# A change to a kernel

A Trainium2 kernel in raw Bass. Each change is traced through the code before it is run; then its result is given, and at the end why.

## The inputs

From the reference program:

~~~python
D_MODEL = 1024
BATCH = 1
SEQ = 1024
DEPTH = 2
GRID_W = 64
CTX_LEN = 256
HEAD_DIM = 64
ROPE_THETA = 10000.0
EPS = 1e-6
ATTN_SCALE = HEAD_DIM ** -0.5
Q_BLOCK = 128
ATT_WIDTH = D_MODEL // 2
ATT_HEADS = ATT_WIDTH // HEAD_DIM
ATT_KV_HEADS = ATT_HEADS // 4
ATT_GROUP = ATT_HEADS // ATT_KV_HEADS
ATT_KV_WIDTH = ATT_KV_HEADS * HEAD_DIM
POOL_WINDOWS = (2, 4, 8, 16)
POOL_WIDTH = D_MODEL // 4
POOL_GROUP_DIM = POOL_WIDTH // len(POOL_WINDOWS)
NA_WIDTH = D_MODEL // 4
NA_HEADS = NA_WIDTH // HEAD_DIM
NA_KH_MAX = 8
NA_KW = 16
MIX_WIDTH = ATT_WIDTH + POOL_WIDTH + NA_WIDTH
IN_SPLITS = (ATT_WIDTH, ATT_KV_WIDTH, ATT_KV_WIDTH, ATT_WIDTH,
             POOL_WIDTH, POOL_WIDTH,
             NA_WIDTH, NA_WIDTH, NA_WIDTH, NA_WIDTH)
IN_OFFSETS = tuple(int(o) for o in np.cumsum((0,) + IN_SPLITS))
IN_WIDTH = IN_OFFSETS[-1]
SPLIT_POINTS = IN_OFFSETS[1:-1]
DEPTH_2 = 1
CHUNK = 64
PLE_DIM = 256
FOX_HEADS = 8
FOX_HEAD_DIM = 64
RWKV_HEADS = 8
DECAY_LORA = 64
def setup_inputs(seed=0):
    out = dict(first_inputs(seed))
    for name, value in second_inputs(seed + 1).items():
        if name != "x":
            out[name + "_2"] = value
    return out
def setup_inputs(seed=0):
    import zlib
    import numpy as np
    out = dict(_drawn_inputs(seed))
    spreads = {}
    factors = {'att_q_gain': 8.0,
     'att_k_gain': 8.0,
     'pool_scale': 3.705,
     'na_q_gain': 8.0,
     'na_k_gain': 8.0,
     'na_rpb': 8.0,
     'k_k_2': 3.84,
     'gn_g_2': 4.255,
     'gn_b_2': 22.029,
     'g_ple_2': 200.0,
     'g_ffn_2': 3.304,
     'conv_b_2': 3.218,
     'p_2': 8.0,
     'w_ple_gate_2': 8.0,
     'w_ple_up_2': 8.0}
    for name, (base, spread) in spreads.items():
        noise = np.random.default_rng([zlib.crc32(name.encode()), seed]).standard_normal(out[name].shape)
        drawn = base * np.exp(spread * noise) if base else spread * noise
        out[name] = __import__('jax').numpy.asarray(drawn.astype(out[name].dtype))
    for name, factor in factors.items():
        out[name] = (out[name] * factor).astype(out[name].dtype)
    return out
~~~

## The kernel

This version passes the check below. Parts that the changes do not touch are left out, as marked.

~~~python
from contextlib import ExitStack
import concourse.bass as bass
import numpy as np
from concourse import mybir
ACT = mybir.ActivationFunctionType
ALU = mybir.AluOpType
AX_X = mybir.AxisListType.X
F32 = mybir.dt.float32
F32R = mybir.dt.float32r
P = 128
D = 1024
KD = D // P
SEQ = 1024
CTX = 256
TOK = SEQ + CTX
HD = 64
GRID_W = 64
# ... lines 18 to 28 left out
CHUNK = 64
D_FF = 2816
FF_TILES = D_FF // P
FOX_TILES = 4
# ... lines 33 to 37 left out
LEVELS = 6
GN_EPS = 64e-5
DECAY_RATE = float(np.exp(-0.5))
def constants():
# ... lines 42 to 67 left out
    i, tt = np.arange(P)[:, None] % CHUNK, np.arange(CHUNK)[None]
# ... lines 69 to 77 left out
    for part in (0, C_LOW):
# ... lines 79 to 94 left out
class Counter:
    def __init__(self, eng, sem):
        self.eng, self.sem, self.n = eng, sem, 0
# ... lines 98 to 101 left out
class Program:
    def __init__(self, nc, ins, out, stack):
        self.nc, self.ins, self.out, self.stack = nc, ins, out, stack
        self.acc = stack.enter_context(nc.psum_tensor("acc", [P, 2, 3 * BANK], F32))
        self.aux = stack.enter_context(nc.psum_tensor("aux", [P, 2, BANK], F32))
        self.names = 0
        self.semaphores = []
# ... lines 109 to 118 stand in the diff
        self.names += 1
        self.semaphores.append(self.nc.alloc_semaphore(f"{name}_{self.names}"))
        return self.semaphores[-1]
# ... lines 122 to 126 left out
    for _ in range(times):
        pg.nc.tensor.matmul(bank[:, 0:P], pg.dense[:], pg.dense[:], start=True, stop=True)
def weight_tiles(w, col0=0):
    return lambda t: w[bass.ds(t + col0 // P, 1)].rearrange("t p k n -> p (t k) n")
# ... lines 131 to 138 left out
def full(ap):
    return ap.bitcast(F32)
class Weights:
    def __init__(self, pg, st, nk, ahead=None):
        self.ahead = ahead is not None
        if ahead:
            self.raw, self.hi, self.lo = ahead.raw, ahead.hi, ahead.lo
        else:
            self.raw = pg.sbuf(st, "weights", [P, 2, nk, P])
            self.hi, self.lo = pg.pair(st, "weights", [P, 2, nk, P])
        self.ones = pg.ones[:].to_broadcast([P, nk * P]).rearrange("p (k n) -> p k n", n=P)
        self.loaded = [pg.sem("weights_loaded") for _ in range(2)]
        self.rounded, self.parted = pg.sem("weights_rounded"), pg.sem("weights_parted")
        self.first_rounded = pg.sem("first_weights_rounded")
# ... lines 153 to 161 stand in the diff
        self.hi, self.lo = pg.pair(st, "weights", [P, 2, nk, P], side)
    def begin(self):
        self.loaded = [self.pg.sem("ahead_loaded") for _ in range(2)]
        self.rounded, self.parted = self.pg.sem("ahead_rounded"), self.pg.sem("ahead_parted")
        self.extra_loaded = self.pg.sem("ahead_extra")
    def fetch(self, queue):
        for b in range(2):
            queue.dma_start(self.raw[:, b], self.tiles(b)).then_inc(self.loaded[b], 16)
        for dst, src in self.extra:
            queue.dma_start(dst, src).then_inc(self.extra_loaded, 16)
        if self.extra:
            queue.wait_ge(self.extra_loaded, 16 * len(self.extra))
    def high(self, act, b):
        act.wait_ge(self.loaded[b], 16)
        self.pg.nc.scalar.copy(self.hi[:, b], self.raw[:, b]).then_inc(self.rounded, 1)
    def low(self, pool, b):
        pool.wait_ge(self.rounded, b + 1)
        self.pg.nc.gpsimd.tensor_tensor(self.lo[:, b], self.raw[:, b], full(self.hi[:, b]), ALU.subtract).then_inc(self.parted, 1)
# ... lines 180 to 195 left out
def part_first(nc, dve, w):
# ... lines 197 to 203 left out
    for j, (b, ks, loaded, parted) in enumerate(pieces):
        dve.wait_ge(loaded, 16)
        nc.vector.tensor_copy(w.hi[:, b, ks], w.raw[:, b, ks]).then_inc(w.first_rounded, 1)
        dve.wait_ge(w.first_rounded, j + 1)
        nc.vector.tensor_tensor(w.lo[:, b, ks], w.raw[:, b, ks], full(w.hi[:, b, ks]), ALU.subtract).then_inc(parted, 1)
def first_weights_high(nc, act, w):
    if w.ahead:
        return
    for b, halves in ((0, (w.half_loaded, w.loaded[0])), (1, (w.loaded[1],))):
        for half in halves:
            act.wait_ge(half, 16)
        nc.scalar.copy(w.hi[:, b], w.raw[:, b]).then_inc(w.first_rounded, 1)
def first_weights_low(nc, pool, w):
# ... lines 217 to 220 left out
    for b in range(2):
        pool.wait_ge(w.first_rounded, b + 1)
        nc.gpsimd.tensor_tensor(w.lo[:, b], w.raw[:, b], full(w.hi[:, b]), ALU.subtract).then_inc(w.parted, 1)
def part_weights(nc, pool, w, acc_ready, n):
# ... lines 225 to 227 left out
    with pool.Fori(1, n // 2) as i:
        for b in range(2):
# ... lines 230 to 233 left out
            nc.gpsimd.tensor_tensor(w.lo[:, b], w.raw[:, b], full(w.hi[:, b]), ALU.subtract).then_inc(w.parted, 1)
def multiply(pg, pe, w, rhs, acc, chunks, nk, acc_ready, acc_free, n, turns=1, maker=None, beside=None):
# ... lines 236 to 238 left out
        hi, lo = rhs[b] if turns == 2 else rhs
# ... lines 240 to 264 left out
        for c0, cn in chunks:
# ... lines 266 to 297 left out
def gemm_store(pg, w_of, n, rhs, z, chunks, nk=KD, func=None, loads=()):
# ... lines 299 to 328 left out
def gemm_residual(pg, cn, w_of, n, rhs, x, parts, nk, store=None, squares=None, maker_in=None, beside_in=None, x_source=None, ahead=None, following=None, late=False):
# ... lines 330 to 332 left out
    with ExitStack() as st:
        w = Weights(pg, st, nk, ahead)
        maker = maker_in(st) if maker_in else None
# ... lines 336 to 345 left out
        with nc.Block() as block:
# ... lines 347 to 392 left out
            def _(dve):
# ... lines 394 to 404 left out
                for t in range(n):
# ... lines 406 to 410 left out
                    for c0, cn, scale in parts:
                        tile = x[:, t, c0:c0 + cn]
                        up = nc.vector.scalar_tensor_tensor(tile, pg.acc[:, t % 2, c0:c0 + cn], 1.0 if scale is None else scale(t), tile,
# ... lines 414 to 457 left out
class Norm:
    def __init__(self, pg, cn, x, h, gain, u, rstd_all):
        self.pg, self.cn, self.x, self.h, self.gain, self.u, self.rstd_all = pg, cn, x, h, gain, u, rstd_all
        self.spread = pg.sem("x_spread")
        self.kept, self.scaled, self.rounded = pg.sem("x_rstd"), pg.sem("x_scaled"), pg.sem("x_rounded")
        self.even_parted, self.odd_parted = pg.sem("even_parted"), pg.sem("odd_parted")
# ... lines 464 to 473 left out
        nc, pg = self.pg.nc, self.pg
# ... lines 475 to 480 left out
        nc, pg = self.pg.nc, self.pg
        hi, lo = self.h
# ... lines 483 to 488 left out
    def gpsimd(self, pool):
        hi, lo = self.h
        for k in range(1, KD, 2):
            pool.wait_ge(self.rounded, k + 1)
            self.pg.nc.gpsimd.tensor_tensor(lo[:, k, :], self.u[1], full(hi[:, k, :]), ALU.subtract).then_inc(self.odd_parted, 1)
    def vector(self, dve):
        nc = self.pg.nc
        hi, lo = self.h
# ... lines 497 to 507 left out
def part_tiles(pg, tiles, dst, loads=()):
    nc = pg.nc
    hi, lo = dst
    rounded, parted = pg.sem("rounded"), pg.sem("parted")
# ... lines 512 to 530 left out
def head_norm(pg, cn, jobs, width, rope):
    nc, I = pg.nc, pg.ins
# ... lines 533 to 535 left out
    with ExitStack() as st:
# ... lines 537 to 545 left out
        with nc.Block() as block:
# ... lines 547 to 589 left out
            def _(dve):
                dve.wait_ge(rms_ready, 1)
                nc.vector.reciprocal(rstd[:], rstd[:]).then_inc(inverted, 1)
                def scale(j):
                    z, gain = jobs[j]
# ... lines 595 to 597 left out
                def turn(j):
                    z, gain = jobs[j]
# ... lines 600 to 623 left out
class Pair:
    def __init__(self, q, maxima, blocks, v, k=None, keys=None, bias=None):
        self.q, self.k, self.keys, self.maxima, self.blocks, self.v, self.bias = q, k, keys, maxima, blocks, v, bias
def pair_attention(pg, cn, pairs, q_cols, totals, ring, first_idle, beside=None, mask=None, parts=None):
# ... lines 628 to 634 left out
        for q0, qn, tiles in pair.blocks:
# ... lines 636 to 699 left out
    with ExitStack() as st:
        qs, q2 = (pg.sbuf(st, k, [P, 2, 2, q_cols], F32R) for k in ("q_both_parts", "q_and_shift"))
        if own_keys:
            ks, k2 = (pg.sbuf(st, k, [P, 2, 2, SEQ], F32R) for k in ("k_twice", "k_rest_and_one"))
# ... lines 704 to 714 left out
        out_copied, summed, inverted = pg.sem("out_copied"), pg.sem("summed"), pg.sem("inverted")
        spread, divided = pg.sem("spread"), pg.sem("divided")
        first_copied, part_rounded, parted = pg.sem("first_copied"), pg.sem("part_rounded"), pg.sem("parted")
# ... lines 718 to 910 left out
                def add(e):
                    dve.wait_ge(exp_done, per_exp * (e + 1))
                    if dve_before[e]:
                        former = max(d for d in dve_adds if d < e)
                        dve.wait_ge(pool_added, pool_before[former + 1])
                    nc.vector.tensor_tensor(beside, probs[:, (e - 1) % ring], probs[:, e % ring], ALU.add).then_inc(dve_added, 1)
# ... lines 917 to 983 left out
    nc, I = pg.nc, pg.ins
# ... lines 985 to 1100 left out
def neighbour_attention(pg, cn, units, v_of, pooling_in, ahead):
# ... lines 1102 to 1104 left out
    groups, by_dve, by_act, before = [], [], [], [0]
    for i, (p, qb, pieces, bias, tiles) in enumerate(units):
# ... lines 1107 to 1202 left out
                def copy(t):
                    i, hh, first, m = groups[t]
                    dve.wait_ge(turned, t + 1)
                    if i >= 2:
                        dve.wait_ge(out_ready, i - 1)
                    nc.vector.tensor_copy(probs_t[:, i % 2, hh, first:first + m], banks[t % 3][:, 0:m * P].rearrange("p (a n) -> p a n", n=P)).then_inc(dve_copied, 1)
# ... lines 1209 to 1233 left out
                def copy(t):
                    i, hh, first, m = groups[t]
                    act.wait_ge(turned, t + 1)
                    if i >= 2:
                        act.wait_ge(out_ready, i - 1)
                    nc.scalar.copy(probs_t[:, i % 2, hh, first:first + m], banks[t % 3][:, 0:m * P].rearrange("p (a n) -> p a n", n=P)).then_inc(act_copied, 1)
# ... lines 1240 to 1271 left out
class Modulation:
    def __init__(self, pg, cn, rows, l, mod, given, groups, slots, banks):
        self.pg, self.cn, self.rows, self.l, self.mod, self.groups, self.slots, self.banks = pg, cn, rows, l, mod, groups, slots, banks
        self.act_c, bias, gain, self.gains = given
        self.bias, self.gain = bias[:, l], gain[:, l]
        self.loaded = [pg.sem("weights_loaded") for _ in slots]
        self.acc_ready, self.copied, self.turned, self.added = pg.sem("mod_ready"), pg.sem("row_copied"), pg.sem("rows_turned"), pg.sem("mod_added")
        self.own = pg.sem("gains_made")
    def fetch(self, queue, i):
        n = len(self.slots)
        if i >= n:
            queue.wait_ge(self.acc_ready, i - n + 1)
        first = 4 * self.groups[i]
        tiles = self.pg.ins["w_mod"][self.l, first:first + 4].rearrange("t p k n -> p t k n")
        queue.dma_start(self.slots[i % n], tiles).then_inc(self.loaded[i % n], 16)
# ... lines 1287 to 1302 left out
    def add(self, dve, i):
        dve.wait_ge(self.turned, i + 1)
        first = 4 * self.groups[i]
        turned = self.banks[i % 2][:, P:2 * P].rearrange("p (c r) -> p c r", r=32)[:, :, 0:2]
        self.pg.nc.vector.tensor_tensor(self.mod[:, first:first + 4, :], turned, self.bias[:, first:first + 4].unsqueeze(2).to_broadcast([P, 4, 2]),
                                        ALU.add).then_inc(self.added, 1)
# ... lines 1309 to 1314 left out
def opening(pg, cn, x, scratch, mod, given, cond, weights):
    nc, I = pg.nc, pg.ins
    act_c, bias, gain, gains = given
    total, squares, _, rstd_all = scratch
    raw, w_hi, w_lo = weights
# ... lines 1320 to 1410 left out
    def __init__(self, pg, st, l, z, out, parts):
        self.pg, self.l, self.z, self.out = pg, l, z, out
        self.parts, first = [], POOL_PAD
        for s0, n in parts:
            self.parts.append((s0, n, first))
            first += n + POOL_PAD
        self.end = first - POOL_PAD
        self.chunks = [(tile, c0, cw) for tile in range(2) for c0, cw in (BOTH if len(parts) == 2 else MAIN)]
        self.inv = pg.sbuf(st, "inv_count", [P, 2, TOK])
        self.wts = pg.sbuf(st, "pool_w", [P, 2, P])
        self.scale = pg.sbuf(st, "pool_scale", [P, 2])
        self.pad = [pg.sbuf(st, "padded", [P, 2, self.end + POOL_PAD]) for _ in range(2)]
        self.loaded, self.own, self.cleared, self.pooled = pg.sem("pool_loaded"), pg.sem("pool_step"), pg.sem("weights_cleared"), pg.sem("pooled")
        self.plan = [("clear", 0, 0), ("clear", 1, 0)]
        for tile in range(2):
            self.plan += [("copy", tile, part) for part in range(len(parts))]
            self.plan += [("level", tile, level) for level in range(2 * tile + 2)]
            self.plan += [("mean", tile, part) for part in range(len(parts))]
            self.plan += [("less", tile, part) for part in range(len(parts))]
    def sync(self, sp):
        I, l = self.pg.ins, self.l
# ... lines 1432 to 1480 left out
    nc, I = pg.nc, pg.ins
    last = l == DEPTH - 1
    narrow = MAIN if last else BOTH
    tiles = [(t, mix[:, t], narrow if t < 4 else BOTH) for t in range(6)]
# ... lines 1485 to 1496 left out
        gain = (0 if j < 4 else 1) if j < 6 else (2 if j < 8 else 3)
# ... lines 1498 to 1529 left out
        raw, w_hi, w_lo = weights
        gains = pg.sbuf(st, "gains", [P, 4])
        ones = pg.ones[:].to_broadcast([P, KD * P]).rearrange("p (k n) -> p k n", n=P)
        hi, lo = h
# ... lines 1534 to 1536 left out
        rounded, parted, small = pg.sem("weights_rounded"), pg.sem("weights_parted"), pg.sem("operands_loaded")
# ... lines 1538 to 1553 left out
                def fetch(j):
                    sp.dma_start(raw[:, j % 2], I["w_in"][l, tiles[j][0]]).then_inc(loaded[j % 2], 16)
# ... lines 1556 to 1724 left out
    def __init__(self, pg, tiles, dst, gate, gates_dram, loads):
        self.pg, self.tiles, self.h, self.gates_dram, self.loads = pg, tiles, dst, gates_dram, loads
        self.n, self.gate, self.ring = len(tiles), gate, gate.shape[1]
        self.gate_loaded = [pg.sem("gate_loaded") for _ in range(self.ring)]
        self.loaded, self.gated, self.rounded = pg.sem("operands_loaded"), pg.sem("gated"), pg.sem("rounded")
        self.even_parted, self.odd_parted = pg.sem("even_parted"), pg.sem("odd_parted")
# ... lines 1731 to 1752 left out
        hi, lo = self.h
# ... lines 1754 to 1756 left out
    def gpsimd(self, pool):
        hi, lo = self.h
        for k in range(1, self.n, 2):
            cols = slice(0, self.tiles[k].shape[-1])
            pool.wait_ge(self.rounded, k + 1)
            self.pg.nc.gpsimd.tensor_tensor(lo[:, k, cols], self.tiles[k], full(hi[:, k, cols]), ALU.subtract).then_inc(self.odd_parted, 1)
    def vector(self, dve):
        hi, lo = self.h
# ... lines 1765 to 1771 left out
def first_block(pg, cn, x_dram, arena, after):
    nc, I = pg.nc, pg.ins
    gates_dram = nc.dram_tensor("mixer_gates", (P, KD, TOK), F32, kind="Internal").ap()
    with ExitStack() as both:
# ... lines 1776 to 1795 left out
        for l in range(DEPTH):
# ... lines 1797 to 1806 left out
            with early, ExitStack() as feats:
# ... lines 1808 to 1815 left out
                squares = [arena[:, b * width:(b + 1) * width] for b in range(3)]
# ... lines 1817 to 1820 left out
def mixers(pg, cn, l, mix, na, pool_z, tables, gates_in, early):
# ... lines 1822 to 1839 left out
        pair_attention(pg, cn, [query_pair(p) for p in range(4)], SEQ + q_ctx * P, [by_head(5), total[:]], 4, 12 if last else 4, by_head(4))
    pg.end_section()
    ahead = Ahead(pg, early, KD, weight_tiles(pg.ins["w_out"][l]))
# ... lines 1843 to 1865 left out
def gemm_gated_residual(pg, w_gate, w_up, p, rhs, x, store, maker_in):
    nc = pg.nc
    nk, n = KD + 2, KD
# ... lines 1869 to 1873 left out
        maker = maker_in([gate[:, 0], gate[:, 1]], rstd_all[:])
# ... lines 1875 to 1969 left out
def gemm_merge(pg, w_rwkv, w_fox, y, gates_dram, merged, ahead):
    nc = pg.nc
    hi, lo = merged
    nk = FOX_TILES
    with ExitStack() as st:
# ... lines 1975 to 1979 left out
        summed, rounded, merged_parted = pg.sem("summed"), pg.sem("rounded"), pg.sem("merged_parted")
# ... lines 1981 to 2046 left out
        pair_attention(pg, cn, [forgetting_pair(p) for p in range(FOX_TILES)], SEQ,
                       [k[:, 0, :].rearrange("p (h n) -> p h n", h=2), total[:]], 3, 24, mask=causal[:, 1, :], parts=parts)
def branches(pg, cn, x, x_store, ahead, names, cols, ops, tail, end_decay, minus_c, drams):
    nc, I = pg.nc, pg.ins
# ... lines 2051 to 2107 left out
    part = lambda t, c: ops[:, t, c * BANK:(c + 1) * BANK]
    shift_index = lambda s: s - slot_of(first_shifted, 0)
    extra = [pg.acc[:, b, 2 * BANK:3 * BANK] for b in range(2)]
    with ExitStack() as st:
        hi, lo = pg.pair(st, "h", [P, KD, SEQ])
        raw_w = pg.sbuf(st, "weights", [P, 2, KD, P])
        pairs = [(ahead.hi, ahead.lo), pg.pair(st, "weights", [P, 2, KD, P])]
        w_hi, w_lo = pairs[1]
# ... lines 2116 to 2120 left out
        raw = pg.sbuf(st, "raw", [P, 1 + SEQ])
# ... lines 2122 to 2127 left out
        squares, last_square = tile(0), tile(2)
        logit, soft, c_sum = (temps[0:H, i:i + 2].rearrange("p a n -> p (a n)") for i in (4, 2, 0))
        loaded = [pg.sem("weights_loaded") for _ in range(2)]
        rounded, parted, small = pg.sem("weights_rounded"), pg.sem("weights_parted"), pg.sem("operands_loaded")
# ... lines 2132 to 2148 left out
        logs_ready, summed, sums_turned, c_stored = pg.sem("logs_ready"), pg.sem("summed"), pg.sem("sums_turned"), pg.sem("c_stored")
        minus_kept = pg.sem("minus_kept")
        def product(out, j, k, c):
            b, at = j % 2, slice(c * BANK, (c + 1) * BANK)
            high, low = pairs[j >= 2]
# ... lines 2154 to 2162 left out
        with nc.Block() as block:
            @block.sync
            def _(sp):
                def fetch(j):
                    sp.dma_start(raw_w[:, j % 2], I[kinds[j][1]][kinds[j][2]]).then_inc(loaded[j % 2], 16)
# ... lines 2168 to 2415 left out
            def _(dve):
                step = Counter(dve, own)
                tt, stt = nc.vector.tensor_tensor, nc.vector.scalar_tensor_tensor
# ... lines 2419 to 2520 left out
def rwkv_scan(pg, cn, z, a_in, b_in, end_decay, tail):
    nc, I = pg.nc, pg.ins
# ... lines 2523 to 2546 left out
    for t, s, _ in order:
# ... lines 2548 to 2558 left out
    with ExitStack() as st:
# ... lines 2560 to 2589 left out
        with nc.Block() as block:
# ... lines 2591 to 2730 left out
            def _(dve):
                step = Counter(dve, own)
                tt = nc.vector.tensor_tensor
# ... lines 2734 to 2737 left out
                def inner(t, s):
# ... lines 2739 to 2754 left out
                    else:
                        kind, j = s
                        if kind == "n":
                            before = across(eye) if j == 0 else four(inv[:, (j - 1) % 2])
                            op = tt(four(inv[:, j % 2]), before, heads, ALU.add)
                        else:
                            before = across(eye) if j == 0 else four(inv_t[:, (j - 1) % 2])
# ... lines 2762 to 2815 left out
            def _(pool):
                pool.wait_ge(loaded, 16)
                across = lambda i: masks[:, 3 + i, :].unsqueeze(1).to_broadcast([P, H, CHUNK])
                def transposed(t, j):
                    if j >= 2 or t >= 2:
                        before = (t, j - 2) if j >= 2 else (t - 2, LEVELS - 2 - (LEVELS - 2 - j) % 2)
                        pool.wait_ge(made, inner_at[before[0], ("g", before[1]) if before[1] else ("nt", 0)] + 1)
                    nc.gpsimd.tensor_tensor(levels_t[:, t % 2, j % 2], ab_t[:, t % 2], across(j), ALU.mult).then_inc(level_t_ready, 1)
                def straight(t, j):
                    if j >= 2 or t >= 2:
                        before = (t, j - 2) if j >= 2 else (t - 2, LEVELS - 1 - (LEVELS - 1 - j) % 2)
# ... lines 2827 to 2835 left out
def rwkv_finish(pg, cn, z, cols, y, bonus_dram, parts, loads, minus_row, causal, c_parts):
    nc, I = pg.nc, pg.ins
    hi, lo = parts
    per_tile = SEQ // P
    with ExitStack() as st:
# ... lines 2841 to 2854 left out
        with nc.Block() as block:
# ... lines 2856 to 2931 left out
            def _(dve):
                tt, stt = nc.vector.tensor_tensor, nc.vector.scalar_tensor_tensor
                nc.vector.memset(eps[:], GN_EPS).then_inc(eps_made, 1)
                def low(p):
                    dve.wait_ge(y_rounded, p + 1)
                    tt(lo[:, p, :], bonus[:, p, :], full(hi[:, p, :]), ALU.subtract).then_inc(y_parted, 1)
                for p in range(R_TILES):
                    dve.wait_ge(mean_ready, p + 1)
                    tt(y[:, p, :], y[:, p, :], pg.acc[:, p % 2, 0:SEQ], ALU.subtract).then_inc(centred, 1)
                dve.wait_ge(rounded, 2)
                tt(c_parts[C_LOW:C_LOW + 2 * FOX_TILES], c_sum, full(c_parts[0:2 * FOX_TILES]), ALU.subtract).then_inc(c_parted, 1)
# ... lines 2943 to 2946 left out
                for p in range(R_TILES):
# ... lines 2948 to 2954 left out
                    tt(bonus[:, p, :], bonus[:, p, :], flat(pg.aux[:]), ALU.mult).then_inc(done, 1)
# ... lines 2956 to 2960 left out
LEFT = ("A11", "S2", "A12", "S1", "S3", "S4", "A22")
RIGHT = ("B11", "T2", "B21", "T1", "T3", "B22", "T4")
SEVEN = len(LEFT)
HALF = KD // 2
class SevenWeights:
    def __init__(self, pg, hi, lo, sums, raws, first_made, n_clear):
        self.pg, self.hi, self.lo, self.sums, self.raws, self.first_made, self.n_clear = pg, hi, lo, sums, raws, first_made, n_clear
        self.loaded = [pg.sem("pair_loaded") for _ in raws]
        self.summed, self.rounded, self.parted = pg.sem("weight_sums"), pg.sem("weights_rounded"), pg.sem("weights_parted")
        self.made = pg.sem("products_made")
    def fetch(self, queue, i, tiles):
        n = len(self.raws)
        for dst, tile in zip(self.raws[i % n], tiles):
            queue.dma_start(dst, tile).then_inc(self.loaded[i % n], 16)
    def block(self, i, o):
# ... lines 2976 to 2979 left out
        return (first, second)[int(name[1]) - 1][:, (int(name[2]) - 1) * HALF:int(name[2]) * HALF, :]
# ... lines 2981 to 3000 stand in the diff
        elif o >= self.n_clear:
            act.wait_ge(self.first_made, 2)
        if LEFT[o][0] == "S":
            act.wait_ge(self.summed, 4 * i + int(LEFT[o][1]))
# ... lines 3005 to 3007 left out
    def low(self, pool, i, o):
        pool.wait_ge(self.rounded, SEVEN * i + o + 1)
        self.pg.nc.gpsimd.tensor_tensor(self.lo[:, o], self.block(i, o), full(self.hi[:, o]), ALU.subtract).then_inc(self.parted, 1)
class SevenNorm:
    def __init__(self, pg, cn, x, operands, gain, kept_sum, first_made):
        self.pg, self.cn, self.x, self.gain, self.kept_sum, self.first_made = pg, cn, x, gain, kept_sum, first_made
        self.hi, self.lo, self.whole = operands
        self.spread, self.scaled, self.rounded = pg.sem("x_spread"), pg.sem("x_scaled"), pg.sem("x_rounded")
        self.even_parted, self.odd_parted = pg.sem("even_parted"), pg.sem("odd_parted")
        self.added, self.sum_rounded, self.sum_parted = pg.sem("x_sums"), pg.sem("sums_rounded"), pg.sem("sums_parted")
        self.sums = [RIGHT.index(name) for name in ("T2", "T1", "T3", "T4")]
        self.added_as = {"T1": 1, "T2": 2, "T3": 3, "T4": 4}
# ... lines 3020 to 3028 left out
        nc, pg = self.pg.nc, self.pg
# ... lines 3030 to 3034 left out
    def ready(self, pe, k):
        if k % 2:
            pe.wait_ge(self.odd_parted, k // 2 + 1)
# ... lines 3038 to 3043 left out
    def round_sum(self, act, i):
        o = self.sums[i]
        act.wait_ge(self.added, self.added_as[RIGHT[o]])
# ... lines 3047 to 3054 stand in the diff
        nc, pg = self.pg.nc, self.pg
        dve.wait_ge(self.spread, 2)
        for k in range(KD):
            tile = self.x[:, k, :]
            nc.vector.scalar_tensor_tensor(tile, tile, self.gain(k), flat(pg.aux[:]), ALU.mult, ALU.mult).then_inc(self.scaled, 1)
            if k % 2:
                dve.wait_ge(self.rounded, k)
                nc.vector.tensor_tensor(self.halves(self.lo, k - 1), self.tile(k - 1), full(self.halves(self.hi, k - 1)), ALU.subtract).then_inc(self.even_parted, 1)
    def part_sum(self, dve, i):
        o = self.sums[i]
        dve.wait_ge(self.sum_rounded, i + 1)
        self.pg.nc.vector.tensor_tensor(self.lo[:, o], self.kept_sum if i == 3 else self.whole[:, o], full(self.hi[:, o]), ALU.subtract).then_inc(self.sum_parted, 1)
    def sums_by_vector(self, dve):
        tt = self.pg.nc.vector.tensor_tensor
# ... lines 3069 to 3072 left out
        tt(t1, b12, b11, ALU.subtract).then_inc(self.added, 1)
        dve.wait_ge(self.added, 1)
        tt(t2, b22, t1, ALU.subtract).then_inc(self.added, 1)
        tt(t3, b22, b12, ALU.subtract).then_inc(self.added, 1)
        dve.wait_ge(self.added, 3)
        dve.wait_ge(self.odd_parted, HALF // 2)
        tt(self.kept_sum, b21, t2, ALU.subtract).then_inc(self.added, 1)
# ... lines 3080 to 3082 left out
class SevenSums:
    def __init__(self, pg, made, banks, held):
        self.pg, self.made, self.banks = pg, made, banks
        self.first, self.level, self.other = held
        self.first_kept, self.bank_free = pg.sem("first_kept"), pg.sem("bank_free")
    def wait_bank(self, pe, i, o):
        if o == 0:
            pe.wait_ge(self.first_kept, i)
        else:
            pe.wait_ge(self.bank_free, (SEVEN - 1) * (i - 1) + o)
    def keep_first(self, act, i):
        act.wait_ge(self.made, SEVEN * i + 1)
        if i:
            act.wait_ge(self.bank_free, (SEVEN - 1) * (i - 1) + 2)
        self.pg.nc.scalar.copy(self.first, self.banks[0]).then_inc(self.first_kept, 1)
    def step(self, dve, i, o, dst):
        tt = self.pg.nc.vector.tensor_tensor
        done = (SEVEN - 1) * i + o - 1
        dve.wait_ge(self.made, SEVEN * i + o + 1)
# ... lines 3102 to 3105 left out
        elif o == 2:
            op = tt(dst[0], self.first, bank, ALU.add)
        elif o == 3:
            dve.wait_ge(self.bank_free, (SEVEN - 1) * i + 1)
            op = tt(self.other, self.level, bank, ALU.add)
        elif o == 4:
            dve.wait_ge(self.bank_free, done)
            tt(dst[3], self.other, bank, ALU.add)
            op = tt(self.level, self.level, bank, ALU.add)
        elif o == 5:
            op = tt(dst[1], self.other, bank, ALU.add)
        else:
# ... lines 3118 to 3124 stand in the diff
    jobs = [(p0, n, t) for p0, n in parts for t in range(KD)]
    n_up, tail = FF_TILES, parts[-1][0]
    n_pairs = n_up - 1
    final = n_pairs - 1
    with ExitStack() as st:
        shape = [P, SEVEN, HALF, BANK]
# ... lines 3131 to 3139 stand in the diff
        more = [pg.sbuf(st, "more", [P, SEQ]) for _ in range(2)]
        taps = pg.sbuf(st, "conv_w_and_b", [P, 4, 2 * FF_TILES])
# ... lines 3142 to 3144 left out
        raws = [(raw_w[:, 0], raw_w[:, 1]), tuple(x[:, k, :].rearrange("p (k n) -> p k n", n=P) for k in (0, 1))]
        raw = [x_flat[:, HALF * SEQ + t * (2 + SEQ):HALF * SEQ + (t + 1) * (2 + SEQ)] for t in range(2)]
        u, u_gate = [more[0][:], x[:, KD - 1, :]], more[1][:]
        kept_sum = x_flat[:, 2 * SEQ:4 * SEQ].rearrange("p (j n) -> p j n", n=BANK)
# ... lines 3149 to 3155 stand in the diff
        ring = [held[:].rearrange("p a n -> p (a n)")[:, 0:SEQ], more[1][:]]
# ... lines 3157 to 3163 stand in the diff
        post = SevenSums(pg, w.made, banks, [held[:, a, :] for a in range(3)])
        tapped, cleared, conv_done, gelu_done, gated = pg.sem("tapped"), pg.sem("cleared"), pg.sem("conv_done"), pg.sem("gelu_done"), pg.sem("gated")
# ... lines 3166 to 3172 left out
        up_tiles = lambda i: [w_up[t] for t in (i, i + FF_TILES)]
        def wait_slot(eng, t):
            if t < n_slots:
                eng.wait_ge(w.made, SEVEN * final + t // 2 + 1)
            else:
                eng.wait_ge(d_made, KD * (1 if t - n_slots < parts[0][1] else 2))
# ... lines 3179 to 3190 stand in the diff
                    sp.wait_ge(gated, i + 1)
                    sp.dma_start(g_dram[:, i, :], u[i % 2]).then_inc(g_stored[i % 2], 16)
                def down_weights(q):
# ... lines 3194 to 3196 left out
                    sp.dma_start(raw_w[:, q % 2, 0:n], w_down[t, :, p0:p0 + n, :]).then_inc(d_loaded[q % 2], 16)
                def fetch_g(t):
# ... lines 3199 to 3201 left out
                    sp.dma_start(stage[t % 2], g_dram[:, t, :]).then_inc(g_loaded[t % 2], 16)
                def fetch_x(k):
                    sp.dma_start(x[:, k, :], x_dram[:, k, :]).then_inc(x_loaded[k], 16)
                for i in range(n_up - 2):
                    if i + 2 < n_pairs:
                        sp.wait_ge(w.parted, SEVEN * (i + 1))
                        w.fetch(sp, i + 2, up_tiles(i + 3))
                    store(i)
                sp.wait_ge(w.parted, SEVEN * n_pairs)
# ... lines 3211 to 3236 left out
            def _(pe):
                def three(out, o, j, start, stop):
                    nc.tensor.matmul(out, w.hi[:, o, j, :], operands[0][:, o, j, :], start=start, stop=False)
                    nc.tensor.matmul(out, w.hi[:, o, j, :], operands[1][:, o, j, :], start=False, stop=False)
# ... lines 3241 to 3247 stand in the diff
                        for c in range(2):
                            out, hi, lo = first_banks[b][c], maker.half(operand_hi, k, c), maker.half(operand_lo, k, c)
                            nc.tensor.matmul(out, f_hi[:, b, k, :], hi, start=(k == 0), stop=False)
                            nc.tensor.matmul(out, f_hi[:, b, k, :], lo, start=False, stop=False)
                            mm = nc.tensor.matmul(out, f_lo[:, b, k, :], hi, start=False, stop=(k == KD - 1))
                        if k == KD - 1:
                            mm.then_inc(first_made, 1)
                for i in range(n_pairs):
                    for o in range(SEVEN):
                        pe.wait_ge(w.parted, SEVEN * i + o + 1)
# ... lines 3258 to 3269 left out
                for q, (p0, n, t) in enumerate(jobs):
# ... lines 3271 to 3273 left out
                    else:
                        pe.wait_ge(post.first_kept, n_pairs)
                        pe.wait_ge(post.bank_free, (SEVEN - 1) * final + (1, 4)[q])
# ... lines 3277 to 3288 left out
                for t in range(SEQ // P):
                    mm = nc.tensor.matmul(pg.aux[:, 0, t:t + 1], total[:, t * P:(t + 1) * P], cn["mean"][:, 0:1], start=True, stop=True)
# ... lines 3291 to 3302 stand in the diff
                    b = q % 2
                    pool.wait_ge(d_loaded[b], 16 * (q // 2) + 16)
                    if q < 2:
                        pool.wait_ge(w.made, SEVEN * final + 2 * q + 2)
                    else:
                        pool.wait_ge(d_made, q - 1)
                    nc.gpsimd.tensor_tensor(d_hi[:, b, 0:n], raw_w[:, b, 0:n], ones[:, 0:n], ALU.mult).then_inc(d_rounded, 1)
                    pool.wait_ge(d_rounded, q + 1)
                    nc.gpsimd.tensor_tensor(d_lo[:, b, 0:n], raw_w[:, b, 0:n], full(d_hi[:, b, 0:n]), ALU.subtract).then_inc(d_parted, 1)
            @block.scalar
            def _(act):
# ... lines 3314 to 3317 left out
                def tap(i, t):
# ... lines 3319 to 3323 left out
                    else:
                        act.wait_ge(post.bank_free, (SEVEN - 1) * (i - 1) + (5, 6)[t])
# ... lines 3326 to 3328 left out
                        act.wait_ge(gated, i)
                    nc.scalar.activation((u[i % 2], u_gate)[t], raw[t][:, 1:SEQ + 1], ACT.Identity, scale=col(conv[1]), bias=col(conv_b)).then_inc(tapped, 1)
# ... lines 3331 to 3339 stand in the diff
                w.high(act, 0, 1)
                w.high(act, 0, 2)
# ... lines 3342 to 3369 left out
                for t in range(SEVEN, FF_TILES):
# ... lines 3371 to 3378 left out
            @block.vector
            def _(dve):
                maker.vector(dve)
                maker.sums_by_vector(dve)
                stt = nc.vector.scalar_tensor_tensor
                for t in range(2):
                    nc.vector.memset(raw[t][:, 0:2], 0.0).then_inc(cleared, 1)
                def part_g(t):
                    dve.wait_ge(g_rounded, t + 1)
                    nc.vector.tensor_tensor(slots[1][:, t % n_slots, :], stage[t % 2], full(slots[0][:, t % n_slots, :]), ALU.subtract).then_inc(g_parted, 1)
# ... lines 3389 to 3393 left out
                def convolve(i):
                    for t, out in enumerate((u[i % 2], u_gate)):
                        col = lambda ap: ap[:, i + t * FF_TILES:i + t * FF_TILES + 1]
# ... lines 3397 to 3406 left out
                for i in range(n_pairs):
# ... lines 3408 to 3412 left out
                    dve.wait_ge(post.bank_free, (SEVEN - 1) * (i + 1))
# ... lines 3414 to 3428 left out
def second_block(pg, cn, x_dram, names, cols, minus_c, end_decay, arena, hold, started):
    nc, I = pg.nc, pg.ins
    dram = lambda name, shape: nc.dram_tensor(name, shape, F32, kind="Internal").ap()
    gates_dram, bonus_dram = dram("gates_spill", (P, 2 * KD, SEQ)), dram("bonus_spill", (P, R_TILES, SEQ))
    qk_dram, v_dram = dram("queries_keys_spill", (P, 2 * FOX_TILES, SEQ)), dram("values_spill", (P, SEQ // P, FOX_TILES * P))
# ... lines 3434 to 3439 stand in the diff
                    ops = arena[:, 0:(R_ALL + 2 * R_TILES) * SEQ].rearrange("p (t n) -> p t n", n=SEQ)
                    x = arena[:, KD * TOK:2 * KD * TOK].rearrange("p (t n) -> p t n", n=TOK)[:, :, 0:SEQ]
                    branches(pg, cn, x, x_dram, started[0], names, cols, ops, arena[:, (R_ALL + 2 * R_TILES) * SEQ:], end_decay, minus_c, (gates_dram, qk_dram, v_dram, pg.c_dram, bonus_dram))
                    pg.end_section()
                    started[1].close()
                    z, a_in, b_in = ops[:, 0:R_ALL], ops[:, R_ALL:R_ALL + R_TILES], ops[:, R_ALL + R_TILES:]
                    rwkv_scan(pg, cn, z, a_in, b_in, end_decay, arena[:, (R_ALL + 2 * R_TILES) * SEQ:])
                    y_rwkv = pg.pair(mix, "y_rwkv", [P, R_TILES, SEQ], side="right")
                    y_fox = pg.sbuf(mix, "y_fox", [P, FOX_TILES, SEQ], side="right")
                    k, v_tok = pg.sbuf(attended, "k", [P, FOX_TILES, SEQ], side="right"), pg.sbuf(attended, "v_tok", [P, SEQ // P, FOX_TILES * P], side="right")
                    c_parts = pg.sbuf(attended, "c_parts", [P, SEQ], F32R, side="right")
# ... lines 3451 to 3454 left out
                    hold.close()
                    pg.end_section()
                    w_fox, w_rwkv = weight_tiles(I["w_o_fox_2"]), weight_tiles(I["w_o_rwkv_2"])
                    fox_parts = pg.pair(join, "y_fox", [P, FOX_TILES, SEQ])
                    forgetting_attention(pg, cn, y_fox, k, v_tok, c_parts, minus_c, minus_row, causal, fox_parts)
                pg.end_section()
                merged = pg.pair(join, "merged", [P, KD, SEQ])
                ahead = Ahead(pg, join, KD, weight_tiles(I["w_out_2"]))
# ... lines 3463 to 3472 stand in the diff
def scale_columns(pg, cols, by):
# ... lines 3474 to 3479 left out
def build(nc, ins, out):
    with ExitStack() as stack:
        pg = Program(nc, ins, out, stack)
        cn = {k: pg.sbuf(stack, k, [P, P]) for k in ("ident", "head_mean")}
        cn["mean"] = pg.sbuf(stack, "mean", [P, 1])
        pg.dense = pg.sbuf(stack, "dense", [P, P])
        cn["eps"] = pg.sbuf(stack, "eps", [P, 1])
        pg.ones = pg.sbuf(stack, "ones", [P, 1])
        cn["ident_r"] = pg.sbuf(stack, "ident_rounded", [P, P], F32R)
        x_dram = nc.dram_tensor("x_between", (P, KD, SEQ), F32, kind="Internal").ap()
# ... lines 3490 to 3492 left out
        pg.rstd = pg.sbuf(stack, "rstd_by_token", [P, TOK // P])
# ... lines 3494 to 3515 left out
        after = lambda raw: Ahead(pg, begun, KD, weight_tiles(ins["w_fox"], 2 * FOX_TILES * P), raw, "right", [(cols["g_mix_2"][:], ins["g_mix_2"])])
# ... lines 3517 to 3534 left out
def lay_out(name, a):
# ... lines 3536 to 3549 left out
    if name == "na_rpb":
        side = GRID_W - 1 - (a.shape[-1] // 2)
        return np.pad(a, ((0, 0), (0, 0), (0, 0), (side, side)))
    return a
def kernel(**inputs):
# ... lines 3555 to 3567 left out
    ins = {name: nc.dram_tensor(f"in_{name}", a.shape, mybir.dt.from_np(a.dtype), kind="ExternalInput").ap()
# ... lines 3569 to 3573 left out
~~~

## The check

Each version is built for the chip and then run in the instruction-level simulator with its race detector on. The run must end, and the outputs must be finite and agree with the reference within bounds. A version can fail by a data race, a semaphore race, a deadlock, NaN or inf, wrong values, a read of memory that it has not written, or a refusal by the build. The simulator fills memory that was never written with NaN and refuses most reads of bytes that still belong to an earlier tile.

## Change 1, to the kernel above

~~~diff
--- before.py
+++ after.py
@@ -109,10 +109,10 @@
     def sbuf(self, st, name, shape, dtype=F32, side="left"):
         self.names += 1
         return st.enter_context(self.nc.sbuf_tensor(f"{name}_{self.names}", shape, dtype, side=side))
-    def alike(self, st, name, shape):
+    def alike(self, st, name, shape, side="left"):
         with ExitStack() as before:
-            plain = self.sbuf(before, name + "_plain", shape)
-        return plain, self.sbuf(st, name, shape, F32R)
+            plain = self.sbuf(before, name + "_plain", shape, side=side)
+        return plain, self.sbuf(st, name, shape, F32R, side)
     def pair(self, st, name, shape, side="left"):
         return (self.sbuf(st, name + "_hi", shape, F32R, side), self.sbuf(st, name + "_lo", shape, F32R, side))
     def sem(self, name):
@@ -153,9 +153,12 @@
         self.half = nk // 2
         self.half_loaded, self.half_parted = pg.sem("half_loaded"), pg.sem("half_parted")
 class Ahead:
-    def __init__(self, pg, st, nk, tiles, raw=None, side="left", extra=()):
+    def __init__(self, pg, st, nk, tiles, raw=None, side="left", extra=(), parts=None):
         self.pg, self.tiles, self.extra = pg, tiles, extra
         self.raw = pg.sbuf(st, "weights", [P, 2, nk, P]) if raw is None else raw
+        if parts:
+            self.hi, self.lo = parts
+            return
         if side == "right":
             with ExitStack() as over:
                 self.plain = pg.sbuf(over, "after_weights", [P, 4 * nk * P], side=side)
@@ -2981,20 +2984,22 @@
     def wait_loaded(self, eng, i):
         n = len(self.raws)
         eng.wait_ge(self.loaded[i % n], 32 * (i // n + 1))
-    def add(self, pool, i):
+    def add(self, pool, i, part=None):
         tt = self.pg.nc.gpsimd.tensor_tensor
         first, second = self.raws[i % len(self.raws)]
         a11, a12, a21, a22 = first[:, 0:HALF], first[:, HALF:], second[:, 0:HALF], second[:, HALF:]
         s1, s2, s3, s4 = (self.sums[:, s] for s in range(4))
-        self.wait_loaded(pool, i)
-        if i:
-            pool.wait_ge(self.parted, SEVEN * i)
-        tt(s1, a21, a22, ALU.add).then_inc(self.summed, 1)
-        pool.wait_ge(self.summed, 4 * i + 1)
-        tt(s2, s1, a11, ALU.subtract).then_inc(self.summed, 1)
-        tt(s3, a11, a21, ALU.subtract).then_inc(self.summed, 1)
-        pool.wait_ge(self.summed, 4 * i + 2)
-        tt(s4, a12, s2, ALU.subtract).then_inc(self.summed, 1)
+        if part != 1:
+            self.wait_loaded(pool, i)
+            if i:
+                pool.wait_ge(self.parted, SEVEN * i)
+            tt(s1, a21, a22, ALU.add).then_inc(self.summed, 1)
+            pool.wait_ge(self.summed, 4 * i + 1)
+            tt(s2, s1, a11, ALU.subtract).then_inc(self.summed, 1)
+        if part != 0:
+            tt(s3, a11, a21, ALU.subtract).then_inc(self.summed, 1)
+            pool.wait_ge(self.summed, 4 * i + 2)
+            tt(s4, a12, s2, ALU.subtract).then_inc(self.summed, 1)
     def high(self, act, i, o):
         if i:
             act.wait_ge(self.made, SEVEN * (i - 1) + o + 1)
@@ -3047,8 +3052,8 @@
         if i == 3:
             act.wait_ge(self.first_made, 2)
         self.pg.nc.scalar.copy(self.hi[:, o], self.kept_sum if i == 3 else self.whole[:, o]).then_inc(self.sum_rounded, 1)
-    def gpsimd(self, pool):
-        for k in range(1, KD, 2):
+    def low(self, pool, *ks):
+        for k in ks:
             pool.wait_ge(self.rounded, k + 1)
             self.pg.nc.gpsimd.tensor_tensor(self.halves(self.lo, k), self.tile(k), full(self.halves(self.hi, k)), ALU.subtract).then_inc(self.odd_parted, 1)
     def vector(self, dve):
@@ -3118,7 +3123,9 @@
             dve.wait_ge(self.bank_free, (SEVEN - 1) * i + 4)
             op = tt(dst[2], self.level, bank, ALU.add)
         op.then_inc(self.bank_free, 1)
-def feed_forward(pg, cn, x, x_dram, g_dram, gain):
+def first_tiles(part):
+    return part[:].rearrange("p o j n -> p (o j n)")[:, 3 * HALF * P:].rearrange("p (b k n) -> p b k n", b=2, n=P)
+def feed_forward(pg, cn, x, x_dram, g_dram, gain, weights):
     nc, I = pg.nc, pg.ins
     w_up, w_down = I["w_up_2"], I["w_down_2"]
     parts = [(0, 7), (7, 7), (14, 8)]
@@ -3131,9 +3138,7 @@
         operand_hi = pg.sbuf(st, "operand_hi", shape, F32R)
         whole, operand_lo = pg.alike(st, "operand_lo", shape)
         operands = (operand_hi, operand_lo)
-        shape = [P, SEVEN, HALF, P]
-        plain, w_hi = pg.alike(st, "weights_hi", shape)
-        w_parts = (w_hi, pg.sbuf(st, "weights_lo", shape, F32R))
+        plain, *w_parts = weights
         sums = pg.sbuf(st, "weight_sums", [P, 4, HALF, P])
         raw_w = pg.sbuf(st, "weights", [P, 2, KD, P])
         held = pg.sbuf(st, "held", [P, 3, BANK])
@@ -3149,7 +3154,7 @@
         slots = [op[:].rearrange("p o j n -> p (o j n)").rearrange("p (s n) -> p s n", n=SEQ) for op in operands]
         n_slots = 2 * SEVEN
         d_hi, d_lo = (part[:].rearrange("p o j n -> p (o j n)")[:, 0:2 * KD * P].rearrange("p (b k n) -> p b k n", b=2, n=P) for part in w_parts)
-        f_hi, f_lo = (part[:].rearrange("p o j n -> p (o j n)")[:, 3 * HALF * P:].rearrange("p (b k n) -> p b k n", b=2, n=P) for part in w_parts)
+        f_hi, f_lo = (first_tiles(part) for part in w_parts)
         sums_flat = sums[:].rearrange("p s j n -> p (s j n)")
         stage = [sums_flat[:, 0:SEQ], sums_flat[:, SEQ:]]
         total = plain[:].rearrange("p o j n -> p (o j n)")[:, 2 * KD * P:2 * KD * P + SEQ]
@@ -3157,7 +3162,6 @@
         ones = pg.ones[:].to_broadcast([P, KD * P]).rearrange("p (k n) -> p k n", n=P)
         banks = [pg.acc[:, b // 3, b % 3 * BANK:(b % 3 + 1) * BANK] for b in range(6)] + [pg.aux[:, 1, :]]
         first_banks = [(banks[2], banks[3]), (banks[4], banks[5])]
-        first_loaded, first_rounded, first_parted = [pg.sem("first_loaded") for _ in range(2)], pg.sem("first_rounded"), pg.sem("first_parted")
         first_made, first_copied = pg.sem("first_made"), pg.sem("first_copied")
         w = SevenWeights(pg, w_parts[0], w_parts[1], sums, raws, first_made, 3)
         maker = SevenNorm(pg, cn, x, (operand_hi, operand_lo, whole), gain, kept_sum, first_made)
@@ -3179,12 +3183,9 @@
         with nc.Block() as block:
             @block.sync
             def _(sp):
-                for b, tile in enumerate(up_tiles(0)):
-                    sp.dma_start(raw_w[:, b], tile).then_inc(first_loaded[b], 16)
+                w.fetch(sp, 0, up_tiles(1))
                 for j, source in enumerate([I["conv_w_2"][j] for j in range(3)] + [I["conv_b_2"]]):
                     sp.dma_start(taps[:, j, :], source).then_inc(taps_loaded, 16)
-                sp.wait_ge(first_parted, 2)
-                w.fetch(sp, 0, up_tiles(1))
                 sp.wait_ge(maker.added, 4)
                 w.fetch(sp, 1, up_tiles(2))
                 def store(i):
@@ -3241,7 +3242,6 @@
                     return nc.tensor.matmul(out, w.lo[:, o, j, :], operands[0][:, o, j, :], start=False, stop=stop)
                 maker.tensor(pe)
                 keep_busy(pg, pg.acc[:, 0], 22)
-                pe.wait_ge(first_parted, 2)
                 for k in range(KD):
                     maker.ready(pe, k)
                     for b in range(2):
@@ -3291,12 +3291,14 @@
                 mm.then_inc(mean_ready, 1)
             @block.gpsimd
             def _(pool):
-                for b in range(2):
-                    pool.wait_ge(first_rounded, b + 1)
-                    nc.gpsimd.tensor_tensor(f_lo[:, b], raw_w[:, b], full(f_hi[:, b]), ALU.subtract).then_inc(first_parted, 1)
-                maker.gpsimd(pool)
+                maker.low(pool, 1, 3)
+                w.add(pool, 0, 0)
+                maker.low(pool, 5)
+                w.add(pool, 0, 1)
+                maker.low(pool, 7)
                 for i in range(n_pairs):
-                    w.add(pool, i)
+                    if i:
+                        w.add(pool, i)
                     for o in range(SEVEN):
                         w.low(pool, i, o)
                 for q, (p0, n, t) in enumerate(jobs):
@@ -3331,9 +3333,6 @@
                 def gelu(i):
                     act.wait_ge(conv_done, 4 * i + 2)
                     nc.scalar.activation(u[i % 2], u[i % 2], ACT.Gelu_apprx_tanh).then_inc(gelu_done, 1)
-                for b in range(2):
-                    act.wait_ge(first_loaded[b], 16)
-                    nc.scalar.copy(f_hi[:, b], raw_w[:, b]).then_inc(first_rounded, 1)
                 maker.scalar(act)
                 w.high(act, 0, 0)
                 maker.round_sum(act, 0)
@@ -3434,6 +3433,7 @@
     pg.c_dram = dram("forget_sums_spill", (2 * FOX_TILES, SEQ))
     with ExitStack() as st:
         gain = lambda name: (lambda k: cols[name][:, k:k + 1])
+        up = ExitStack()
         with ExitStack() as join:
             with ExitStack() as mix:
                 with ExitStack() as attended:
@@ -3463,10 +3463,14 @@
                 gemm_merge(pg, w_rwkv, w_fox, (y_rwkv, fox_parts), gates_dram, merged, ahead)
             xT = pg.sbuf(st, "xT", [P, KD, SEQ], side="right")
             squares = pg.sbuf(join, "squares", [P, 3, SEQ])
-            gemm_residual(pg, cn, weight_tiles(I["w_out_2"]), KD, merged, xT, [(0, SEQ, None)], KD, store=x_dram, squares=[squares[:, b] for b in range(3)], x_source=x_dram, ahead=ahead)
+            shape = [P, SEVEN, HALF, P]
+            w_parts = *pg.alike(up, "weights_hi", shape, "right"), pg.sbuf(up, "weights_lo", shape, F32R, "right")
+            first_up = Ahead(pg, join, KD, lambda b: I["w_up_2"][b * FF_TILES], parts=[first_tiles(part) for part in w_parts[1:]])
+            gemm_residual(pg, cn, weight_tiles(I["w_out_2"]), KD, merged, xT, [(0, SEQ, None)], KD, store=x_dram, squares=[squares[:, b] for b in range(3)], x_source=x_dram, ahead=ahead, following=first_up)
         pg.end_section()
-        feed_forward(pg, cn, xT, x_dram, dram("feed_forward_spill", (P, FF_TILES, SEQ)), gain("g_ffn_2"))
+        feed_forward(pg, cn, xT, x_dram, dram("feed_forward_spill", (P, FF_TILES, SEQ)), gain("g_ffn_2"), w_parts)
         pg.end_section()
+        up.close()
         h = pg.pair(st, "h", [P, KD, SEQ])
         norm = lambda u, rstd_all: Norm(pg, cn, xT, h, gain("g_ple_2"), u, rstd_all)
         gemm_gated_residual(pg, weight_tiles(I["w_ple_gate_2"]), weight_tiles(I["w_ple_up_2"]), I["p_2"], h, xT, pg.out, norm)
~~~

### Trace

Step 1. The diff, in order.
- `alike` gains `side`, and both the freed plain tile and the F32R tile take it.
- `Ahead.__init__` gains `parts`: hi and lo become given views, with an early return after `raw`.
- `SevenWeights.add` is cut into part 0 (s1, s2) and part 1 (s3, s4).
- `SevenNorm.gpsimd` becomes `low(pool, *ks)`.
- `first_tiles` is new, and `feed_forward` takes `weights` instead of allocating them.
- The semaphores `first_loaded`, `first_rounded` and `first_parted` go, with their DMAs, ACT copies, Pool subtracts and the PE wait.
- `w.fetch(sp, 0, ...)` moves to the front of SP.
- Pool's opening becomes low(1,3), add part 0, low(5), add part 1, low(7).
- `second_block` allocates the weights on the right under `up`, makes `first_up`, passes `following=first_up`, and closes `up` later.

Step 2. Do the views agree in shape? A part is [P, 7, 4, 128], or 3584 columns. From 3·4·128 = 1536 there remain 2048 = 2·8·128, so `first_tiles` gives [P, 2, 8, 128]. `w_parts = *pg.alike(...), pg.sbuf(...)` is (plain, hi, lo), and `w_parts[1:]` is (hi, lo). In `feed_forward`, `plain, *w_parts = weights` leaves [hi, lo], and `w_parts[0]`, `w_parts[1]` are indexed as before. `self.hi[:, b]` on the view is [P, 8, 128], like `raw[:, b]`. The shapes agree.

Step 3. Who writes f_hi and f_lo now? `Ahead.fetch` loads `self.tiles(b)`, which is `I["w_up_2"][b * FF_TILES]`: tiles 0 and 22, exactly `up_tiles(0)`. `high` waits `loaded[b] >= 16` and copies into the F32R hi; `low` waits `rounded >= b + 1` and subtracts into the F32R lo. These are the operations of the removed code on the same engines, with SBUF operands only, so Pool touches no PSUM. `extra` is empty, so its wait is skipped. `begin`, `fetch`, `high` and `low` never use `self.plain`, which the early return leaves unset. The calls for `following` inside `gemm_residual` are left out; the parameter was already in its signature.

Step 4. Does PE read f_hi and f_lo in order without `pe.wait_ge(first_parted, 2)`? The writes belong to `gemm_residual`'s `nc.Block()`. The reads sit in another block after `pg.end_section()`. The same crossing already carries `started[0]`, whose `ahead.hi` and `ahead.lo` `branches` multiplies with. The body of `end_section` is not printed. The other removed waits were `first_rounded`, for a subtract that has gone, and SP's `first_parted`, which protected `raw_w` from a reload.

Step 5. Is `raw_w` free for the earlier `w.fetch(sp, 0, up_tiles(1))`? `raws[0]` is `(raw_w[:, 0], raw_w[:, 1])`. Its former tenants, tiles 0 and 22, now lie in `first_up.raw`, a separate buffer of `join`. Printed readers of `raw_w` are `w.add`, `w.high`, `w.low` and later `d_*`. `loaded[0]` reaches 32 from two DMAs, and `wait_loaded(0)` asks 32, the full count of both. The next fetch into slot 0 is i = 2, after `w.parted >= 7`. No old reader remains.

Step 6. The sums on Pool, i = 0. Part 0 waits 32, makes s1 (summed 1), waits 1, and makes s2 (summed 2). low(5) comes between. Part 1 makes s3 (summed 3), waits 2, and makes s4 (summed 4). Cross-core staleness on Pool needs a reader of partitions another core wrote; here s2 and s4 also wait on the counts of s1 and s2. Part 1 reads a11, a21 and a12 behind part 0's load wait on the same sequencer. Calls for i = 1..20 use `part=None`: both tests hold, so the body is the old one, with waits 7i, 4i+1 and 4i+2. `if i:` skips exactly the second i = 0 call.

Step 7. Can the interleaving lock? ACT runs `maker.scalar` before `w.high`, so `rounded` reaches 8 without Pool's sums as far as printed lines show. DVE's `kept_sum` waits `odd_parted >= HALF // 2` = 2, and low(1,3) gives 2 before Pool waits on any weight DMA. PE's k = 5 needs `odd_parted` 3, behind a DMA wait that SP issues first with no condition. ACT's `w.high(act, 0, 1)` is S2 and waits summed 2, made before low(5), which needs only rounded 6. The `odd_parted` counts 1..4 still belong to k = 1, 3, 5, 7. No cycle appears.

Step 8. Do regular blocks overwrite the first tiles? They occupy blocks 3..6. `high` for o ≥ `n_clear` = 3 waits `first_made >= 2`, and `low` for that block waits on `rounded` behind it. Blocks 0..2 are clear of them. SP's second fetch overwrites x tiles 0 and 1 after `maker.added >= 4`, as before. `sums` is a fresh buffer; its later use as `stage` is unchanged. PE's `keep_busy` writes columns 0..127 of bank 0, while `first_banks` are banks 2..5.

Step 9. Allocation order. On the right, `mix` and `attended` have closed; then come xT, a plain that is freed, hi at the same place, and lo. `up.close()` frees lo then hi while xT remains, last in first out. `plain` backs `total`, as before, at the same bytes as hi. `h` (64 KiB) is allocated only after `up.close()`. Former right-side bytes (y_rwkv) were last read in `gemm_merge`, an earlier call.

Step 10. Space during `gemm_residual`. Printed: fox_parts 32768, merged 65536, ahead 24576, squares 12288, first_up.raw 8192, xT 32768, hi and lo 28672, which is 204800 bytes. `feed_forward` already holds: operands 114688, weights 28672, sums 8192, raw_w 8192, held 6144, more 8192, taps 704, xT 32768, which is 207552 bytes, with the same standing tiles and a few unseen ones. The new peak is 2752 bytes below one that fits, against 224 − 16, about 208 KiB usable. `Weights` with `ahead` allocates nothing. Only small unseen tiles in lines 336 to 345, or an unseen `join` tile, could spoil it. None of that size is shown, so the total stays open by a small amount.

Step 11. Semaphores. The section of merge and residual gains the five of `begin`; `feed_forward` loses four. The semaphore limit is not approached by any printed count.

Step 12. Weighing. No printed line gives a race, a missing writer or a cycle. The riskiest new access is PE's read of f_hi and f_lo with no semaphore in its own block; it rests on `pg.end_section()` after the block of `gemm_residual` that writes them. Next come the tight space and the unseen handling of `following`. The forecast is that the check is met.

Verdict before the run: it passes the check (chance of passing: 84 in 100).

### Result

The version failed with a data race.

~~~text
RaceCondition: Single-core race (core 0)
WRITE(xT_572) without proper synchronization with prior op READ(xT_572) which is Pool instruction #746, but this WRITE is only synchronized with Pool instructions through #745.
Prior Instruction I-32257 :  PL TensorTensor wait:S[x_rounded_626]>=6 out=[dt.float32r@operand_lo_608_set+4608:[[14336, 128], [6144, 2], [1, 512]]] in=[dt.float32@xT_572_set+5120:[[8192, 128], [1, 1024]], dt.float32@operand_hi_606_set+4608:[[14336, 128], [6144, 2], [1, 512]]] op=AluOpType.subtract  update:S[odd_parted_628]++1
Current Instruction I-33671 : DVE Memset out=[dt.float32@xT_572_set+5122:[[8192, 128], [1, 2]]] mode=Const constant=0  update:S[cleared_635]++1
~~~

## Trying a fix

The current write is DVE's memset of `raw[1]`: it starts at HALF·SEQ + 2 + SEQ = 4096 + 1026 = 5122, two columns inside tile 5 (5120 to 6143). The prior read is Pool #746, `low` for k = 5, recognisable by `x_rounded` >= 6. DVE's last printed `odd_parted` wait before the memset asks 2, which covers k = 1 and 3. Coverage through #745 likely comes from ACT's `w.high(act, 0, 1)`, waiting for s2, then `part_sum`. Formerly s2 followed all four odd tiles, so that chain covered k = 5; `maker.low(pool, 5)` after `w.add(pool, 0, 0)` broke it. The repair needs `odd_parted` >= 3 before the memsets. Waiting there keeps Pool's new order. `raw[0]` starts in tile 4, which Pool does not part, so `odd_parted` does not concern it; later writes into `raw` wait on products that follow low(7).

~~~diff
--- before.py
+++ after.py
@@ -3381,4 +3381,5 @@
                 maker.sums_by_vector(dve)
                 stt = nc.vector.scalar_tensor_tensor
+                dve.wait_ge(maker.odd_parted, HALF // 2 + 1)
                 for t in range(2):
                     nc.vector.memset(raw[t][:, 0:2], 0.0).then_inc(cleared, 1)
~~~

Only Pool raises `odd_parted`, in the order k = 1, 3, 5, 7, so count 3 puts the memset after low(5); the fourth increment follows the three counted. No cycle: low(5) needs `rounded` 6, which precedes this point, and the sums of part 0, fed by SP's unconditional first fetch. No space or semaphore is added. The remaining risk is a later fault hidden by this one, such as another wait in left-out lines that relied on Pool's old order. Chance of passing: 89 in 100.

The patched version passed the check.

The pass confirms that ordering DVE's memsets after low(5) closes the reported race; the patched version was not run on a chip. The patch cures the fault: count 3 is the least that covers tile 5, and Pool's new order stays. It gives up clearing `raw` before low(5) has finished. That later writes into `raw` are safe was partly a guess, since `step`'s `dst` arguments are left out.

## Why change 1 failed

A wait covers only the instructions up to the one whose increment it counts. A read that moves behind that instruction drops out of every chain that starts from it. The Trainium skill's architecture page says that engines run in parallel and order only by semaphores.

In the passing kernel `maker.gpsimd(pool)` came before `w.add(pool, 0)`, so whatever was ordered after a sum was also ordered after the read of tile 5. The link from the sum to DVE, likely through ACT, is not printed in full. A chip can be harmed: a zero written before `low` reads tile 5 makes the low part 0 − hi in the cleared columns. The run reported the missing order, not such a value.

The trace in hindsight. No step visited DVE's `nc.vector.memset(raw[t][:, 0:2], 0.0)` or the view `raw = [x_flat[:, HALF * SEQ + ...`. Step 7 examined the new order on Pool, but only for deadlock: it noted that `kept_sum` needs `odd_parted` 2 and that s2 comes "before low(5)", then closed with "No cycle appears". It did not ask which writes over x had relied on low(5) and low(7) preceding the sums. Step 8 checked overwrites of x only for tiles 0 and 1; placing the start of `raw[1]` in its tile there would have led to the missing wait.

Step 12 therefore named the wrong riskiest access: PE's read of the first tiles was not what the checker reported, and the patched version passed with that read unchanged. Its claim that no printed line gives a race passed over the printed memset and the moved low(5), and its forecast of a pass was false. The byte totals in step 10 (204800, 207552) and the semaphore counts in step 11 recount correctly. Step 4's list of the other removed waits is incomplete: ACT's waits on `first_loaded` went as well, together with the copies that they guarded. That omission did not cause the failure.

To carry over. When a change moves one engine's reads behind an instruction whose semaphore is waited on, list every later writer of the bytes read, views of reused buffers and writers on the same engine included, and find for each a wait, an explicit drain, or a chain of waits, that still covers the moved read. For a moved write, list the later readers as well.
